# A change to a kernel

A Trainium2 kernel in Tile. Each change is traced through the code before it is run; then its result is given, and at the end why.

## The inputs

From the reference program:

~~~python
D_MODEL = 1024
BATCH = 1
SEQ = 1024
DEPTH = 1
DEC_BATCH = 1
DEC_SEQ = 32
PAST_LEN = 512
CHUNK = 64
N_HEADS = 16
HEAD_DIM = 64
ATTN_WIDTH = N_HEADS * HEAD_DIM
CONV_WIDTH = D_MODEL
CONV_K = 31
CONV_HIST = CONV_K - 1
Q_BLOCK = 128
EPS = 1e-6
OFF_Q = 0
OFF_K = OFF_Q + ATTN_WIDTH
OFF_V = OFF_K + ATTN_WIDTH
OFF_F = OFF_V + ATTN_WIDTH
OFF_GA = OFF_F + N_HEADS
OFF_UA = OFF_GA + ATTN_WIDTH
OFF_UB = OFF_UA + CONV_WIDTH
OFF_GB = OFF_UB + CONV_WIDTH
OFF_MA = OFF_GB + CONV_WIDTH
OFF_MB = OFF_MA + D_MODEL
IN_WIDTH = OFF_MB + D_MODEL
kernel_name = "fox_conformer_gated_hybrid_step"
_drawn_inputs = setup_inputs
def setup_inputs(seed: int = 0) -> dict:
    key = jax.random.key(seed)
    ks = jax.random.split(key, 20)
    nrm = lambda k, shape, scale: jax.random.normal(k, shape, jnp.float32) * scale
    return {
        "x_prompt": nrm(ks[0], (BATCH, SEQ, D_MODEL), 1.0),
        "x_sample": nrm(ks[1], (DEC_BATCH, DEC_SEQ, D_MODEL), 1.0),
        "cache_k": nrm(ks[2], (DEPTH, DEC_BATCH, PAST_LEN, N_HEADS, HEAD_DIM), 1.0),
        "cache_v": nrm(ks[3], (DEPTH, DEC_BATCH, PAST_LEN, N_HEADS, HEAD_DIM), 1.0),
        "cache_logf": jax.nn.log_sigmoid(nrm(ks[4], (DEPTH, DEC_BATCH, PAST_LEN, N_HEADS), 1.0) + 2.5),
        "state_conv": nrm(ks[5], (DEPTH, DEC_BATCH, CONV_HIST, CONV_WIDTH), 0.5),
        "norm_g": 1.0 + nrm(ks[6], (DEPTH, D_MODEL), 0.02),
        "w_in": nrm(ks[7], (DEPTH, D_MODEL, IN_WIDTH), D_MODEL ** -0.5),
        "b_f": jax.random.uniform(ks[8], (DEPTH, N_HEADS), jnp.float32, 1.0, 4.0),
        "q_g": 1.0 + nrm(ks[9], (DEPTH, HEAD_DIM), 0.02),
        "k_g": 1.0 + nrm(ks[10], (DEPTH, HEAD_DIM), 0.02),
        "w_dw": nrm(ks[11], (DEPTH, CONV_K, CONV_WIDTH), CONV_K ** -0.5),
        "b_dw": nrm(ks[12], (DEPTH, CONV_WIDTH), 0.02),
        "ln_g": 1.0 + nrm(ks[13], (DEPTH, CONV_WIDTH), 0.02),
        "ln_b": nrm(ks[14], (DEPTH, CONV_WIDTH), 0.02),
        "w_pa": nrm(ks[15], (DEPTH, ATTN_WIDTH, D_MODEL), ATTN_WIDTH ** -0.5),
        "w_pb": nrm(ks[16], (DEPTH, CONV_WIDTH, D_MODEL), CONV_WIDTH ** -0.5),
        "w_out": nrm(ks[17], (DEPTH, D_MODEL, D_MODEL), D_MODEL ** -0.5),
    }
def setup_inputs(seed=0):
    import zlib
    import numpy as np
    out = dict(_drawn_inputs(seed))
    spreads = {}
    factors = {'cache_logf': 6.42, 'q_g': 8.0, 'b_dw': 7.667, 'ln_g': 8.0, 'ln_b': 8.0}
    for name, (base, spread) in spreads.items():
        noise = np.random.default_rng([zlib.crc32(name.encode()), seed]).standard_normal(out[name].shape)
        drawn = base * np.exp(spread * noise) if base else spread * noise
        out[name] = __import__('jax').numpy.asarray(drawn.astype(out[name].dtype))
    for name, factor in factors.items():
        out[name] = (out[name] * factor).astype(out[name].dtype)
    return out
~~~

## The kernel

This version passes the check below. Parts that the changes do not touch are left out, as marked.

~~~python
from contextlib import ExitStack
import numpy as np
import concourse.bass as bass
import concourse.tile as tile
from concourse import mybir
F32 = mybir.dt.float32
F32R = mybir.dt.float32r
BF16 = mybir.dt.bfloat16
AF = mybir.ActivationFunctionType
ALU = mybir.AluOpType
AX = mybir.AxisListType
D = 1024
T = 1024
TS = 32
TT = T + TS
PAST = 512
H = 16
HD = 64
KT = 8
CH = 352
KC = 31
EPS = 1e-6
UW = 30 + T + 30 + TS
CW = T + 30 + TS
LNO = ((0,), (1, 2), (3,), (4, 5), (6,), (7,), ())
LNEXP = "natural_log_exp_and_others"
NFILL = 22
R_U, R_V, R_QK, R_G, R_A = 0.25, 0.17, 0.19, 0.27, 0.12
NWARM = 46
SAT = (2, 6, 10, 14)
SKEYS = PAST + TS
VC = 260
GROUPS = ("ua", "ub", "ga", "ma", "k", "q", "gb", "mb")
OUTW = ("pb", "pa", "out")
WIDX = {(g, f): i * 8 + f for i, g in enumerate(GROUPS + OUTW) for f in range(8)}
V_NG, V_BDW, V_LNG, V_LNB, V_QG, V_KG, V_WDW, V_BF = 0, 8, 16, 24, 32, 33, 34, 282
NV = 298
C_ID, C_CM, C_SM, C_BO, C_KM = 0, 128, 256, 288, 416
NCST = 544
WSP = ((0, 3), (3, 6), (6, 8))
XCH = ((0, 256), (256, 384), (640, 416))
def build(tc, xT, xt, wv, wf, ckT, cv, clT, stT, vec, cst, yT, kT, vO, lfO, cpT, csT):
    nc = tc.nc
    es = ExitStack()
    PS = bass.MemoryType.PSUM
    def pool(name, bufs=1, stack=es, **kw):
        return stack.enter_context(tc.tile_pool(name=name, bufs=bufs, reuse_waits="tile", **kw))
    dram = es.enter_context(tc.tile_pool(name="scr", bufs=1, space=bass.MemoryType.DRAM))
    s_q = dram.tile([2, D, T], F32, name="s_q")
    s_k = dram.tile([2, D, T], F32, name="s_k")
    s_v = dram.tile([8, 128, D], F32, name="s_v")
    s_vs = dram.tile([TS, D], F32, name="s_vs")
    s_aq = dram.tile([H, 8, T], F32, name="s_aq")
    s_ak = dram.tile([H, 8, T], F32, name="s_ak")
    s_cs = dram.tile([H, SKEYS], F32, name="s_cs")
    s_g = {g: dram.tile([8, 128, TT], F32, name=f"s_{g}") for g in ("ma", "mb", "ga", "gb")}
    s_ya = dram.tile([8, 128, TT], F32, name="s_ya")
    s_y = dram.tile([8, 128, TT], F32, name="s_y")
    s_o = dram.tile([8, 128, TT], F32, name="s_o")
    s_m = dram.tile([128, TT], F32, name="s_m")
# ... lines 61 to 63 left out
    mean = lnp.tile([128, TT], F32, name="mean")
    rstd = lnp.tile([128, TT], F32, name="rstd")
    rawp = [wp]
    def f32(ap):
        return ap.bitcast(F32)
    def load_raw(key, offset=2000):
        with tc.high_priority(offset=offset):
            rawp.append(rawp.pop(0))
            raw = rawp[-1].tile([128, KT, 128], F32, name="raw", tag="raw", bufs=1)
            nc.sync.dma_start(raw, wf[WIDX[key]])
        return raw
    def split_w(raw, offset=2000):
        with tc.high_priority(offset=offset):
            wh = wp.tile([128, KT, 128], F32R, name="wh", tag="wh")
            sides["wh"] = nc.scalar.copy(wh, raw)
            wl = wp.tile([128, KT, 128], F32R, name="wl", tag="wl")
            for k0, k1 in WSP:
                nc.gpsimd.tensor_sub(wl[:, k0:k1, :], raw[:, k0:k1, :], f32(wh[:, k0:k1, :]))
        return wh, wl
    def mms(ps, w, rh, rl, sl, kts=range(KT), first=True, last=True):
        wh, wl = w
        n, N = 0, 3 * len(kts)
        for kt in kts:
            for a, b in ((wh, rh), (wl, rh), (wh, rl)):
                nc.tensor.matmul(ps, a[:, kt, :], b(kt, sl), start=(first and n == 0), stop=(last and n == N - 1))
                n += 1
    def csl(c):
        return slice(c * CH, (c + 1) * CH)
    late = []
    chores = []
    sides = {}
    pace = {"tick": 0, "n": 0, "rate": 0.0, "credit": 0.0}
    def later(n, fn):
        pace["n"] += 1
        late.append((pace["tick"] + n, pace["n"], fn))
        late.sort(key=lambda e: e[:2])
    def beat():
# ... lines 101 to 105 left out
        while pace["credit"] >= 0 and (taps or chores):
            if chores:
                cost, fn = chores.pop(0)
                fn()
            else:
                cost = taps.pop(0)() or 1.0
            pace["credit"] -= cost
    plan = []
    split = {}
    def fetch():
        if plan:
            key = plan.pop(0)
            if not plan:
                rawp[:] = [wp]
            split[key] = split_v(key[1]) if key[0] == "v" else split_w(load_raw(key))
    def steps(key, rh, rl, pspool, evac):
        w = split.pop(key) if key in split else split_w(load_raw(key))
        for c in range(3):
            ps = pspool.tile([128, CH], F32, name="pj", tag="pj")
# ... lines 125 to 131 left out
            with tc.high_priority(offset=4000):
                evac(c, csl(c), ps)
            yield True
    def proj(*a):
        for _ in steps(*a):
            pass
    xp = pool("xp")
    xh = xp.tile([128, KT, TT], F32R, name="xh", tag="h")
    xl = xp.tile([128, KT, TT], F32R, name="xl", tag="l")
    X = lambda kt, sl: xh[:, kt, sl]
    XL = lambda kt, sl: xl[:, kt, sl]
    sg = pool("sg")
    def t352(name, bufs):
        return sg.tile([128, CH], F32, name=name, tag=name, bufs=bufs)
# ... lines 146 to 148 left out
    class Banks:
        n = 0
        def tile(self, *a, **k):
            self.n += 1
            return (pq if self.n % 5 == 4 else pjA).tile(*a, **k)
# ... lines 154 to 162 left out
    def pump(n):
        for _ in range(min(n, len(taps))):
            taps.pop(0)()
    PCS = ((0, T, 0), (T + 30, TS, T))
    def shift_of(y):
        shift = cvp.tile([128, TT], F32, name="shift", bufs=1)
        ones = cvp.tile([128, 128], F32R, name="ones", bufs=1)
        nc.gpsimd.memset(f32(ones), 1.0)
        yr = vp.tile([128, CW], F32R, name="yr", bufs=1)
        nc.scalar.copy(yr, y)
        later(5, lambda: shift_sums(ones, yr, shift))
    def shift_sums(ones, yr, shift):
        with tc.high_priority(offset=3000):
            for c in range(3):
                pm = st.tile([128, 512], F32, name="psh", tag="st")
                for a, b in pieces(c * CH, CH):
                    o = slice(b.start - 30, b.stop - 30)
                    nc.tensor.matmul(pm[:, a], ones, yr[:, o], start=True, stop=True)
                nc.scalar.mul(shift[:, csl(c)], pm[:, :CH], 1.0 / 128)
        nc.sync.dma_start(s_m, shift)
        sides["shift"] = shift
        taps[:0] = sums(0)
    def kept(f, y):
        nc.sync.dma_start(s_y[f, :, :T], y[:, :T])
        nc.sync.dma_start(s_y[f, :, T:], y[:, T + 30:])
    def from_shift(f, y):
        shift = sides["shift"]
        for o, n, a in PCS:
            nc.vector.tensor_sub(y[:, o:o + n], y[:, o:o + n], shift[:, a:a + n])
    def into_sums(f, y):
        for o, n, a in PCS:
            if f == 0:
                nc.vector.tensor_copy(mean[:, a:a + n], y[:, o:o + n])
            else:
                nc.vector.tensor_add(mean[:, a:a + n], mean[:, a:a + n], y[:, o:o + n])
        with tc.issue_after(sides["wh"].ins):
            nc.scalar.activation(y, y, AF.Square)
        eng = nc.vector if f == 6 else nc.gpsimd
        for o, n, a in PCS:
            if f == 0:
                eng.tensor_copy(rstd[:, a:a + n], y[:, o:o + n])
            else:
                eng.tensor_add(rstd[:, a:a + n], rstd[:, a:a + n], y[:, o:o + n])
        if f == 7:
            sides["ready"] = True
    def sums(f):
        return [lambda: from_shift(f, sides["y", f]), lambda: into_sums(f, sides["y", f])]
    def conv_taps(f):
        u = us.pop(f)
        def tap(i):
            w = vec_t[:, V_WDW + f * KC + i:V_WDW + f * KC + i + 1]
            if i == 0:
                y = sides["y", f] = cvt[0].tile([128, CW], F32, name="y", tag="y")
                nc.scalar.activation(y, u[:, 0:CW], AF.Identity, bias=vcol(V_BDW, f), scale=w)
                return 0.1
            y = sides["y", f]
            t = nc.vector.scalar_tensor_tensor(y, u[:, i:i + CW], w, y, op0=ALU.mult, op1=ALU.add)
            if f == 7:
                tc.keep_in_program_order(t)
            if i == KC - 1:
                kept(f, y)
        items = [lambda i=i: tap(i) for i in range(KC)]
        if f == 7:
            taps.extend(pend + items)
            pend.clear()
        else:
            taps.extend(items[:4] + pend + items[4:])
            pend[:] = sums(f) if f else []
    def pieces(o, n):
        if o + n <= T:
            return ((slice(0, n), slice(30 + o, 30 + o + n)),)
        return ((slice(0, T - o), slice(30 + o, 30 + T)), (slice(T - o, n), slice(60 + T, 60 + T + TS)))
    def u_tile(f):
        if f > 2:
            pump(len(taps) - 66)
        u = us[f] = cvt[0].tile([128, UW], F32, name="u", tag="u", bufs=3 if f < 7 else 1)
        nc.gpsimd.memset(u[:, 0:30], 0.0)
        nc.sync.dma_start(u[:, 30 + T:60 + T], stT[f])
        return u
    def u_done(f):
        u = us[f]
        nc.sync.dma_start(cpT[f], u[:, T:T + 30])
        nc.sync.dma_start(csT[f], u[:, 62 + T:62 + T + 30])
        conv_taps(f)
    def u_steps(f, pj):
        u = u_tile(f)
        def ev_ub(c, sl, ps):
            for a, b in pieces(c * CH, CH):
                nc.scalar.copy(u[:, b], ps[:, a])
            if c == 2:
                for b in (slice(30, 30 + T), slice(60 + T, 60 + T + TS)):
                    sides["sigmoid"] = nc.scalar.activation(u[:, b], u[:, b], AF.Sigmoid)
        def ev_ua(c, sl, ps):
            for a, b in pieces(c * CH, CH):
                nc.vector.tensor_mul(u[:, b], ps[:, a], u[:, b])
# ... lines 258 to 261 left out
    def u_proj(*a, **k):
        for _ in u_steps(*a, **k):
            pass
    xi = ExitStack()
    xip = pool("xip", 1, stack=xi, side="right")
    vec_t = cp.tile([128, NV], F32, name="vec_t")
    cst_t = xip.tile([128, NCST], F32, name="cst_t")
    xtok = {}
    def load_tok(t):
        r = min(128, TT - 128 * t)
        xtok[t] = xip.tile([128, D], F32, name="xtok", tag="xtok", bufs=9)
        if r < 128:
            nc.gpsimd.memset(xtok[t], 0.0)
        nc.sync.dma_start(xtok[t][:r], xt[128 * t:128 * t + r, :])
    order = ExitStack()
    E = mybir.EngineType
    order.enter_context(tc.manual_schedule(engines={E.PE, E.DVE, E.Activation}))
    raws = [xip.tile([128, KT, 128], F32, name="raw0", tag="raw0", bufs=2) for _ in range(2)]
    with tc.high_priority(offset=9000):
# ... lines 281 to 289 left out
        idle = xip.tile([128, CH], F32R, name="idle")
        nc.vector.memset(f32(idle), 0.0)
        warm = tr.tile([128, 512], F32, name="warm", tag="tr")
        for i in range(NWARM):
            nc.tensor.matmul(warm[:, :256], idle[:, :128], idle[:, :256], start=(i == 0), stop=(i == NWARM - 1))
    def vcol(base, f):
        return vec_t[:, base + f:base + f + 1]
    eps_t = cp.tile([128, 1], F32, name="eps_t")
    nc.vector.memset(eps_t, EPS)
    ident = cp.tile([128, 128], F32, name="ident")
    smask = cp.tile([128, TS], F32, name="smask")
    kmask = cp.tile([128, 128], F32, name="kmask")
    bones = cp.tile([128, 128], F32R, name="bones", tag="ob")
    qg8 = cp.tile([128, 1], F32, name="qg8")
    qs_t = cp.tile([128, 8, TS], F32, name="qs_t")
    ks_t = cp.tile([128, 8, TS], F32, name="ks_t")
    os_t = cp.tile([128, 8, TS], F32, name="os_t")
    rs9 = cp.tile([128, 9], F32, name="rs9")
    cq = cp.tile([128, 4], F32, name="cq")
    nc.vector.memset(rs9, 1.0)
    nc.scalar.preload_act_table_set(LNEXP)
    def newton(out, v, y):
        nc.vector.tensor_mul(out, y, y)
        nc.vector.scalar_tensor_tensor(out, out, -0.5, v, op0=ALU.mult, op1=ALU.mult)
        return nc.vector.scalar_tensor_tensor(out, out, 1.5, y, op0=ALU.add, op1=ALU.mult)
    half = slice(0, D // 2), slice(D // 2, D)
    rows = lambda t: min(128, TT - 128 * t)
    def squares(t, act=True, sl=slice(0, D), acc=None):
        r = rows(t)
        acc = rs9[:r, t:t + 1] if acc is None else acc
        sq = xip.tile([128, D], F32, name="sq", tag="sq", bufs=2)[:r, sl]
        x = xtok[t][:r, sl]
        if act:
            nc.scalar.activation(sq, x, AF.Square, accum_out=acc)
        else:
            nc.vector.scalar_tensor_tensor(sq, x, 1.0, x, op0=ALU.mult, op1=ALU.mult, accum_out=acc)
    def root(t0, nt):
        rs = rs9[:, t0:t0 + nt]
        v, y = [xip.tile([128, 4], F32, name=f"n4{i}", tag=f"n4{i}", bufs=2)[:, :nt] for i in range(2)]
        nc.vector.tensor_scalar(v, rs, 1.0 / D, EPS, op0=ALU.mult, op1=ALU.add)
        nc.scalar.activation(y, v, AF.Ln)
        nc.scalar.activation(y, y, AF.Exp, scale=-0.5)
        return lambda: newton(rs, v, y)
    def scale(t, h, pool=False):
        r = rows(t)
        x, f = xtok[t][:r, half[h]], rs9[:r, t:t + 1]
        if pool:
            nc.gpsimd.tensor_scalar(x, x, f, 1.0, op0=ALU.mult, op1=ALU.mult)
        else:
            nc.vector.tensor_scalar(x, x, f, None, op0=ALU.mult)
    behind = []
    def x_split(c, ws, u, jobs, ahead={}):
        o, n = XCH[c]
        sl = slice(o, o + n)
        pss = [pj.tile([128, 512], F32, name="pj", tag="pj") for _ in range(2)]
        def project(kt):
            for w, ps in zip(ws, pss):
                mms(ps[:, :n], w, X, XL, sl, range(kt, kt + 1), kt == 0, kt == KT - 1)
            if kt == KT - 1:
                for a, b in pieces(o, n):
                    nc.scalar.copy(u[:, b], pss[0][:, a])
                nc.vector.tensor_copy(ua0[:, sl], pss[1][:, :n])
                if c == 2:
                    for o2, n2, a2 in PCS:
                        b = slice(30 + o2, 30 + o2 + n2)
                        nc.scalar.activation(u[:, b], u[:, b], AF.Sigmoid)
                        nc.vector.tensor_mul(u[:, b], ua0[:, a2:a2 + n2], u[:, b])
        for kt in range(KT):
            pt = tr.tile([128, 512], F32, name="ptx", tag="tr") if kt % 3 == 2 else st.tile([128, 512], F32, name="ptx", tag="st")
            for j in range((n + 127) // 128):
                nc.tensor.transpose(pt[:, 128 * j:128 * j + 128],
                                    xtok[o // 128 + j][:, 128 * kt:128 * kt + 128], ident)
            nc.scalar.mul(xh[:, kt, sl], pt[:, :n], vcol(V_NG, kt))
# ... lines 363 to 374 left out
    ua0 = xip.tile([128, TT], F32, name="ua0")
    ws0 = [[xip.tile([128, KT, 128], F32R, name=a, tag=a, bufs=2) for a in ("wh0", "wl0")] for _ in range(2)]
    def high(i, p):
        ks = slice(*WSP[p])
        nc.scalar.copy(ws0[i][0][:, ks, :], raws[i][:, ks, :])
    def low(i, p, eng):
        ks = slice(*WSP[p])
        eng.tensor_sub(ws0[i][1][:, ks, :], raws[i][:, ks, :], f32(ws0[i][0][:, ks, :]))
    part = cp.tile([128, 1], F32, name="part")
    squares(0)
    squares(1, sl=half[0])
    squares(1, False, half[1], part)
    nc.vector.tensor_add(rs9[:, 1:2], rs9[:, 1:2], part)
    step = root(0, 2)
    high(0, 0)
    step()
    scale(0, 0)
    scale(1, 0, True)
    scale(1, 1, True)
    scale(0, 1)
    high(1, 0)
    low(0, 0, nc.vector)
    steps_of = {}
    def rooted(t0, nt):
        steps_of[t0] = root(t0, nt)
    def consts():
        nc.vector.tensor_copy(smask, cst_t[:, C_SM:C_SM + TS])
        nc.vector.tensor_copy(kmask, cst_t[:, C_KM:C_KM + 128])
        nc.vector.tensor_copy(bones, cst_t[:, C_BO:C_BO + 128])
        nc.vector.tensor_scalar(qg8, vec_t[:, V_QG:V_QG + 1], 0.125, None, op0=ALU.mult)
# ... lines 405 to 410 left out
    V, G = nc.vector, nc.gpsimd
    x_split(0, ws0, u0, {
        0: [lambda: low(1, 0, V), lambda: high(0, 1), lambda: low(0, 1, G)],
        1: [lambda: high(1, 1), lambda: low(1, 1, V), lambda: high(0, 2), lambda: low(0, 2, G)],
        2: [lambda: high(1, 2), lambda: low(1, 2, G), lambda: squares(2), lambda: squares(4, False)],
        3: [lambda: squares(3, sl=half[0]), lambda: squares(3, False, half[1], part),
            lambda: V.tensor_add(rs9[:, 3:4], rs9[:, 3:4], part)],
        4: [lambda: rooted(2, 3)],
        5: [lambda: scale(2, 0), lambda: scale(3, 0, True), lambda: scale(4, 0)],
        6: [lambda: scale(3, 1, True), lambda: scale(2, 1)],
        7: [lambda: scale(4, 1)]}, {5: lambda: steps_of[2]()})
    x_split(1, ws0, u0, {
        0: [lambda: squares(5), lambda: squares(6, False)],
        1: [lambda: squares(7)],
        2: [lambda: squares(8), lambda: rooted(5, 4)],
        4: [lambda: steps_of[5](), lambda: scale(5, 0), lambda: scale(6, 0, True)],
        5: [lambda: scale(7, 0), lambda: scale(8, 0), lambda: scale(6, 1, True)],
        6: [lambda: scale(5, 1), lambda: scale(7, 1)],
        7: [lambda: scale(8, 1)]})
# ... lines 430 to 441 left out
    z = zp.tile([128, 9, H], F32, name="z")
# ... lines 443 to 445 left out
    xsm = vp.tile([128, KT, TS], F32, name="xsm", bufs=1)
    nc.vector.tensor_add(xsm, f32(xh[:, :, T:]), f32(xl[:, :, T:]))
    def split_v(c):
        wh2, wl2, raws2 = [], [], []
        for hf in range(2):
            with tc.high_priority(offset=1500):
                raw = vp.tile([128, 4, VC], F32, name="vraw", tag="vraw", bufs=2)
                nc.sync.dma_start(raw, wv[c, :, hf * 4:hf * 4 + 4, :])
                wh = vp.tile([128, 4, VC], F32R, name="vwh", tag="vwh", bufs=4)
                nc.scalar.copy(wh, raw)
                wl = vp.tile([128, 4, VC], F32R, name="vwl", tag="vwl", bufs=4)
                for k in (0, 2):
                    nc.gpsimd.tensor_sub(wl[:, k:k + 2, :], raw[:, k:k + 2, :], f32(wh[:, k:k + 2, :]))
            wh2.append(wh)
            wl2.append(wl)
            raws2.append(raw)
        def running():
            ps = pj.tile([128, 512], F32, name="pjs", tag="pj")
            for n in range(2):
                for j in range(4):
                    nc.tensor.matmul(ps[32 * j:32 * j + 32, :VC], xsm[:, 2 * j + n, :],
                                     raws2[j // 2][:, (2 * j + n) % 4, :], start=(n == 0), stop=(n == 1))
            pace["credit"] -= 1.3
            later(4, lambda: gathered(ps))
        def gathered(ps):
            v4 = vp.tile([TS, 4, VC], F32, name="v4", tag="v4", bufs=1)
            for j in range(4):
                nc.scalar.copy(v4[:, j, :], ps[32 * j:32 * j + 32, :VC])
            vs = vp.tile([TS, VC], F32, name="vs", tag="vs", bufs=1)
            nc.vector.tensor_reduce(vs, v4.rearrange("p j n -> p n j"), axis=AX.X, op=ALU.add)
            nc.vector.tensor_copy(z[:TS, 8, 4 * c:4 * c + 4], vs[:, 256:])
            nc.sync.dma_start(vO[T:, 256 * c:256 * c + 256], vs[:, :256])
            nc.sync.dma_start(s_vs[:, 256 * c:256 * c + 256], vs[:, :256])
# ... lines 479 to 482 left out
    for c in range(4):
# ... lines 484 to 488 left out
            def shifted():
                shift_of(sides["y", 0])
# ... lines 491 to 493 left out
        for t in range(8):
            ps = pj.tile([128, 512], F32, name="pjv", tag="pj")
            n = 0
            for kt in range(KT):
                sl = slice(t * 128, t * 128 + 128)
                wh, wl = wh2[kt // 4][:, kt % 4, :], wl2[kt // 4][:, kt % 4, :]
                for a, b in ((xh[:, kt, sl], wh), (xl[:, kt, sl], wh), (xh[:, kt, sl], wl)):
                    nc.tensor.matmul(ps[:, :VC], a, b, start=(n == 0), stop=(n == 23))
                    n += 1
                beat()
            if t == 2:
                fetch()
            vf = vp.tile([128, 256], F32, name="vf", tag="vf", bufs=6)
            nc.scalar.copy(vf, ps[:, :256])
            nc.scalar.copy(z[:, t, 4 * c:4 * c + 4], ps[:, 256:260])
            nc.sync.dma_start(vO[t * 128:t * 128 + 128, 256 * c:256 * c + 256], vf)
            nc.sync.dma_start(s_v[t, :, 256 * c:256 * c + 256], vf)
    pvw.close()
    fp = pool("fp", 1, stack=pv, side="right")
    NZ = 9 * H
    zf = z.rearrange("p a b -> p (a b)")
    def small(name):
        return fp.tile([128, NZ], F32, name=name, tag=name)
    lf = fp.tile([128, 9, H], F32, name="lf")
    lfs = lf, lf.rearrange("p a b -> p (a b)")
    def log_sigmoid():
        lf, lff = lfs
        az, ee, s2, ac = small("az"), small("ee"), small("s2"), small("ac")
        V = nc.vector
# ... lines 523 to 541 left out
    def forget_sums():
        lfT = fp.tile([H, TT], F32, name="lfT")
        def turned(c):
            pt = tr.tile([128, 512], F32, name="ptr", tag="tr")
            for t in range(4 * c, min(4 * c + 4, 9)):
                r = 128 if t < 8 else TS
                nc.tensor.transpose(pt[:H, (t % 4) * 128:(t % 4) * 128 + r], lf[:r, t, :], ident[:r, :r])
            w = min(512, TT - c * 512)
            chores.append((0.4, lambda: nc.vector.tensor_copy(lfT[:, c * 512:c * 512 + w], pt[:H, :w])))
            if c == 2:
                forget_rows(lfT)
        for c in range(3):
            later(14 * c + 8, lambda c=c: turned(c))
    def forget_rows(lfT):
        on16 = fp.tile([H, T], F32R, name="on16")
        nc.gpsimd.memset(f32(on16), 1.0)
        ls = fp.tile([H, SKEYS], F32, name="ls")
        nc.sync.dma_start(ls[:, :PAST], clT)
        cc = fp.tile([H, T], F32, name="cc")
        csm = fp.tile([H, SKEYS], F32, name="csm")
        ch, cl, nch, ncl = [fp.tile([H, T], F32R, name=n) for n in ("ch", "cl", "nch", "ncl")]
        V = nc.vector
# ... lines 564 to 573 left out
        def out():
            nc.gpsimd.memset(cc, 0.0)
            for dst, rows in ((s_aq, (cc,) * 4 + (on16, on16, ch, cl)), (s_ak, (on16,) * 4 + (nch, ncl, on16, on16))):
                for i, rw in enumerate(rows):
                    nc.sync.dma_start(dst[:, i, :], rw if rw is cc else f32(rw))
            for h in range(H):
                nc.sync.dma_start(cq[32 * (h % 4):32 * (h % 4) + 32, h // 4:h // 4 + 1],
                                  s_cs[h, PAST:].rearrange("(n o) -> n o", o=1))
# ... lines 582 to 584 left out
    def qk(g, f):
        gv, dst, smp = (vec_t[:, V_KG:V_KG + 1], s_k, ks_t) if g == "k" else (qg8, s_q, qs_t)
        qn = tp.tile([128, TT], F32, name="qn", tag="qn")
        def ev(c, sl, ps):
            sqf = tp.tile([128, CH], F32, name="sqf", tag="sqf")
            sqh = tp.tile([128, CH], F32R, name="sqh", tag="sqh", bufs=3)
            sql = tp.tile([128, CH], F32R, name="sql", tag="sql", bufs=3)
            nc.scalar.activation(sqf, ps, AF.Square)
            nc.scalar.copy(sqh, sqf)
            def low():
                nc.vector.tensor_sub(sql, sqf, f32(sqh))
            later(2, low)
            later(11, lambda: root(c, sl, ps, sqh, sql))
        def root(c, sl, ps, sqh, sql):
            pm = st.tile([128, 512], F32, name="pst", tag="st")
            nc.tensor.matmul(pm[:, :CH], bones, sqh, start=True, stop=False)
            nc.tensor.matmul(pm[:, :CH], bones, sql, start=False, stop=True)
            ri = tp.tile([128, CH], F32, name="ri", tag="ri")
            nc.scalar.activation(ri, pm[:, :CH], AF.Ln, bias=eps_t, scale=1.0 / HD)
            nc.scalar.activation(ri, ri, AF.Exp, scale=-0.5)
            def scaled():
                nc.vector.scalar_tensor_tensor(qn[:, sl], ps, gv, ri, op0=ALU.mult, op1=ALU.mult)
                later(6, lambda: out(c))
            later(4, scaled)
        def out(c):
            n = CH if c < 2 else T - 2 * CH
            o = slice(c * CH, c * CH + n)
            qh = tp.tile([128, CH], F32R, name="qh", tag="qh")
            ql = tp.tile([128, CH], F32R, name="ql", tag="ql")
            nc.scalar.copy(qh[:, :n], qn[:, o])
            nc.gpsimd.tensor_sub(ql[:, :n], qn[:, o], f32(qh[:, :n]))
            nc.sync.dma_start(dst[0, f * 128:(f + 1) * 128, o], f32(qh[:, :n]))
            nc.sync.dma_start(dst[1, f * 128:(f + 1) * 128, o], f32(ql[:, :n]))
            if c == 2:
                if g == "k":
                    nc.sync.dma_start(kT[f], qn)
                nc.gpsimd.tensor_scalar(smp[:, f, :], qn[:, T:TT], 1.0, 1.0, op0=ALU.mult, op1=ALU.mult)
        proj((g, f), X, XL, pj, ev)
    def tables_again(last="sigmoid"):
        t = nc.scalar.preload_act_table_set(LNEXP)
        tc.add_manual_dep(t.ins, sides[last].ins.name,
                          mybir.DependencyInfo(mybir.DependencyClass.NoSync, mybir.DependencyReason.DATA),
                          reason="tables behind another's")
        sides["tables"] = t
# ... lines 629 to 641 left out
    def gate_steps(g, f, pj):
        def ev(c, sl, ps):
            t = t352("t", 3)
            if g == "ga":
                sides["silu"] = nc.scalar.activation(t, ps, AF.Silu)
            else:
                nc.scalar.copy(t, ps)
            nc.sync.dma_start(s_g[g][f, :, sl], t)
        return steps((g, f), X, XL, pj, ev)
    class Head:
        def __init__(self, h):
            self.h = h
        def load(self):
            h = self.h
            self.q = [hp.tile([n, T], F32R, name=a, tag=a) for a, n in (("QA", 72), ("QB", 128), ("KA", 72),
                                                                        ("KB", 128))]
            QA, QB, KA, KB = self.q
            hs = slice(64 * h, 64 * h + 64)
            nc.sync.dma_start(f32(QA[0:64]), s_q[0, hs, :])
            nc.sync.dma_start(f32(QA[64:72]), s_aq[h])
# ... lines 662 to 667 left out
            if h % 2 == 0:
                self.V = heads[h + 1].V = hp.tile([128, 8, 128], F32, name="V", tag="V")
# ... lines 670 to 701 left out
    def filler():
        for n in range(NFILL):
            yield from gate_steps(*fills.pop(0), opening if n < 2 else pq)
    class Opening:
        n = 0
        def tile(self, shape, dt, **k):
            self.n += 1
            if self.n == 2:
                return psT.tile([128, 512], dt, name="pj", tag="T")[:, :CH]
            if self.n == 4:
                return psS.tile([128, 1, 512], dt, name="pj", tag="S1")[:, 0, :CH]
            return pq.tile(shape, dt, **k)
    opening = Opening()
    flow = filler()
    def fill(n):
        for _ in range(n):
            next(flow, None)
    class Sample:
        def __init__(self, g):
            self.g = g
        def load(self):
            g = self.g
            self.kc = kc = ap.tile([128, 2, PAST], F32, name="kc", tag="kc", bufs=1)
            nc.sync.dma_start(kc, ckT[2 * g:2 * g + 2].rearrange("a p n -> p a n"))
            self.vc = vc = ap.tile([128, 4, 256], F32, name="vc", tag="ot")
            nc.sync.dma_start(vc, cv[:, :, 256 * g:256 * g + 256])
            self.pf = pf = ap.tile([128, SKEYS], F32, name="pf", tag="pf", bufs=1)
            for j in range(4):
                nc.sync.dma_start(pf[32 * j:32 * j + 32, :], s_cs[4 * g + j:4 * g + j + 1, :].broadcast_to([32, SKEYS]))
        def scores(self):
            g, kc, pf = self.g, self.kc, self.pf
            ps = [psT.tile([128, 512], F32, name="psR", tag="T") for _ in range(2)]
            for j in range(4):
                rows = slice(64 * (j % 2), 64 * (j % 2) + 64)
                q = qs_t[rows, 2 * g + j // 2, :]
                nc.tensor.matmul(ps[0][32 * j:32 * j + 32, :], q, kc[rows, j // 2, :], start=True, stop=True)
                nc.tensor.matmul(ps[1][32 * j:32 * j + 32, :TS], q, ks_t[rows, 2 * g + j // 2, :],
                                 start=True, stop=True)
            nc.vector.scalar_tensor_tensor(pf[:, :PAST], ps[0], cq[:, g:g + 1], pf[:, :PAST],
                                           op0=ALU.add, op1=ALU.subtract)
            nc.vector.scalar_tensor_tensor(pf[:, PAST:], ps[1][:, :TS], cq[:, g:g + 1], pf[:, PAST:],
                                           op0=ALU.add, op1=ALU.subtract)
            nc.vector.tensor_add(pf[:, PAST:], pf[:, PAST:], smask)
            nm = ap.tile([128, 3], F32, name="nm", tag="nm", bufs=6)
            nc.vector.tensor_reduce(nm[:, 0:1], pf, axis=AX.X, op=ALU.max, negate=True)
            nc.scalar.activation(pf, pf, AF.Exp, bias=nm[:, 0:1], accum_out=nm[:, 1:2])
            nc.vector.reciprocal(nm[:, 2:3], nm[:, 1:2])
            nc.vector.tensor_scalar(pf, pf, nm[:, 2:3], None, op0=ALU.mult)
        def turn(self):
            pf = self.pf
            self.pts = pts = ap.tile([128, 7, 128], F32, name="pts", tag="kc", bufs=1)
            g = self.g
            self.vn = pts[:TS, 5:7, :].rearrange("p a n -> p (a n)")
            nc.sync.dma_start(pts[:TS, 5:7, :], s_vs[:, 256 * g:256 * g + 256].rearrange("p (a n) -> p a n", a=2))
            pt = psT.tile([128, 512], F32, name="ptr2", tag="T")
            for b in range(4):
                nc.tensor.transpose(pt[:, 128 * b:128 * b + 128], pf[:, 128 * b:128 * b + 128], ident)
            nc.scalar.copy(pts[:, 0:4, :], pt.rearrange("p (b q) -> p b q", b=4))
            pt = psT.tile([128, 512], F32, name="ptr2", tag="T")
            nc.tensor.transpose(pt[:TS, :128], pf[:, PAST:], ident)
            nc.scalar.copy(pts[:TS, 4, :], pt[:TS, :128])
        def values(self):
            vc, vn, pts, g = self.vc, self.vn, self.pts, self.g
            po = psT.tile([128, 512], F32, name="po", tag="T")
            for p in range(2):
                for b in range(5):
                    for j in (2 * p, 2 * p + 1):
                        o = po[64 * (j % 2):64 * (j % 2) + 64, 32 * p:32 * p + 32]
                        js, qs = slice(64 * j, 64 * j + 64), slice(32 * j, 32 * j + 32)
                        v, t = (vc[:, b, js], pts[:, b, qs]) if b < 4 else (vn[:, js], pts[:TS, 4, qs])
                        nc.tensor.matmul(o, v, t, start=(b == 0), stop=(b == 4))
            nc.vector.tensor_copy(os_t[:, 2 * g:2 * g + 2, :], po[:, :64].rearrange("p (a n) -> p a n", a=2))
    class Attend:
        def __init__(self, head):
            self.head, self.acc, self.nm = head, {}, {}
        def most(self, i):
            QA, _, KA, _ = self.head.q
            nk = (i + 1) * 128
            nb = 1 if nk <= 512 else 2
            ps = psS.tile([128, nb, 512], F32, name="psS", tag="S" if nb == 2 else "S1")
            w = nk // nb
            for b in range(nb):
                nc.tensor.matmul(ps[:, b, :w], QA[:, i * 128:i * 128 + 128], KA[:, b * w:b * w + w],
                                 start=True, stop=True)
            r = i % 4
            if r == 0:
                self.nm[i // 4] = ap.tile([128, 4], F32, name="nm4", tag="nm4", bufs=4)
            nm = self.nm[i // 4]
            nc.vector.tensor_tensor_reduce(ps[:, :nb, :w], ps[:, :nb, :w],
                                           wmask[:, T - nk:].rearrange("p (b n) -> p b n", b=nb), -1.0, 1e30,
                                           op0=ALU.add, op1=ALU.min, accum_out=nm[:, r:r + 1])
        def least(self, c):
            pt = psT.tile([128, 512], F32, name="pm", tag="T")
            nc.tensor.transpose(pt[:4, :128], self.nm[c], ident)
            nc.vector.tensor_mul(self.head.q[0][64:68, 512 * c:512 * c + 512].rearrange("p (b n) -> p b n", b=4),
                                 pt[:4, :128].unsqueeze(1).broadcast_to([4, 4, 128]),
                                 ident[:4, :4].unsqueeze(2).broadcast_to([4, 4, 128]))
        def weights(self, c, j):
            QA, QB, KA, KB = self.head.q
            ps = psT.tile([128, 512], F32, name="psT", tag="T")
            q0 = max(0, 128 * (j - 4 * c))
            ks, qs = slice(128 * j, 128 * j + 128), slice(512 * c + q0, 512 * c + 512)
            nc.tensor.matmul(ps[:, q0:], KB[:, ks], QB[:, qs], start=True, stop=False)
            nc.tensor.matmul(ps[:, q0:], KA[:, ks], QA[:, qs], start=False, stop=True)
            if j >= 4 * c:
                diag = ps[:, q0:q0 + 128]
                nc.vector.tensor_add(diag, diag, kmask)
            p = PT[c]
            with tc.issue_after(sides["tables"].ins):
                sides['weights'] = nc.scalar.activation(p[:, j, q0:], ps[:, q0:], AF.Exp)
            if j == 1:
                self.acc[c] = ap.tile([128, 512], F32, name="acc", tag=f"acc{c}{self.head.h % 2}", bufs=1)
                nc.gpsimd.tensor_add(self.acc[c], p[:, 0, :], p[:, 1, :])
            elif j:
                a = self.acc[c]
                nc.gpsimd.tensor_add(a[:, q0:], a[:, q0:], p[:, j, q0:])
        def values(self, c):
            e = self.head.h % 2
            V, ot, p = self.head.V, self.head.ot, PT[c]
            hd = slice(64 * e, 64 * e + 64)
            njb = 4 * c + 4
            po = psT.tile([128, 512], F32, name="po", tag="T")
            for j in range(0, njb, 2):
                q0 = 256 if j == njb - 2 else 0
                for o in range(2):
                    nc.tensor.matmul(po[64 * o:64 * o + 64, q0:], V[:, j + o, hd], p[:, j + o, q0:],
                                     start=(j == 0), stop=(j == njb - 2), skip_group_check=True)
            osl = slice(c * 512, c * 512 + 512)
            own = slice(64 * e, 64 * e + 64)
            oth = slice(64 - 64 * e, 128 - 64 * e)
            nc.scalar.copy(ot[own, osl], po[oth, :])
            nc.vector.tensor_add(ot[own, osl], ot[own, osl], po[own, :])
        def sums(self, other):
            four = [(c, e, a.acc[c]) for c in range(2) for e, a in enumerate((other, self))]
            pl = psT.tile([128, 512], F32, name="pl", tag="T")
            for i, (c, e, acc) in enumerate(four):
                nc.tensor.matmul(pl[32 * i:32 * i + 32, :], ones_f[:, 0:32], acc, start=True, stop=True)
            ln = self.acc[0]
            nc.scalar.activation(ln, pl, AF.Ln)
            self.g = ap.tile([128, T], F32, name="ga", tag="kc", bufs=1)
            nc.sync.dma_start(self.g, s_g["ga"][self.head.h // 2, :, :T])
            ot = self.head.ot
            rs = self.acc[1], ap.tile([128, 512], F32, name="rs", tag="rs", bufs=1)
            yield
            for i, (c, e, acc) in enumerate(four):
                for u in range(2):
                    q = 64 * e + 32 * u
                    with tc.issue_after(sides["weights"].ins):
                        nc.scalar.activation(rs[c][q:q + 32, :], ln[32 * i:32 * i + 32, :], AF.Exp, scale=-1.0)
                if e:
                    nc.gpsimd.tensor_mul(rs[c], rs[c], self.g[:, c * 512:c * 512 + 512])
                yield
            for c in range(2):
                osl = slice(c * 512, c * 512 + 512)
                nc.vector.tensor_mul(ot[:, osl], ot[:, osl], rs[c])
                if c == 0:
                    yield
            nc.sync.dma_start(s_o[self.head.h // 2, :, :T], ot)
    PT = [ap.tile([128, 4 * n, 512], F32, name=f"pt{n}", bufs=1) for n in (1, 2)]
    for n, pt_ in enumerate(PT):
        for j in range(4 * n, 4 * n + 4, 2):
            nc.gpsimd.memset(pt_[:, j + 1, 128 * (j % 4):128 * (j % 4) + 128], 0.0)
    att = [Attend(h) for h in heads]
    cmask = ap.tile([128, 128], F32, name="cmask", tag="kc", bufs=1)
    nc.sync.dma_start(cmask, cst[:, C_CM:C_CM + 128])
    wmask = ap.tile([128, T], mybir.dt.bfloat16, name="wmask", bufs=1)
    nc.gpsimd.memset(wmask[:, :T - 128], 0.0)
    nc.gpsimd.tensor_copy(wmask[:, T - 128:], cmask)
    sample = {4 * h + 4: Sample(g) for g, h in enumerate(SAT)}
    def over_channels(acc, put):
        for c in range(3):
            pm = psT.tile([128, 512], F32, name="psn", tag="T")
            nc.tensor.matmul(pm[:, :CH], ones_f, acc[:, csl(c)], start=True, stop=True)
            put(csl(c), pm[:, :CH])
            yield
    def layernorm():
        shift = sides["shift"]
        for _ in range(4):
            yield
        yield from over_channels(mean, lambda sl, ps: nc.scalar.mul(mean[:, sl], ps, 1.0 / D))
        def put(sl, ps):
            t = t352("t", 3)
            nc.scalar.activation(t, mean[:, sl], AF.Square)
            nc.vector.scalar_tensor_tensor(rstd[:, sl], ps, 1.0 / D, t, op0=ALU.mult, op1=ALU.subtract)
            nc.vector.tensor_add(mean[:, sl], mean[:, sl], shift[:, sl])
            nc.vector.tensor_scalar(rstd[:, sl], rstd[:, sl], EPS, None, op0=ALU.add)
        yield from over_channels(rstd, put)
        for c in range(6):
            sl = slice(c * CH // 2, c * CH // 2 + CH // 2)
            v, y = rstd[:, sl], t352("t", 3)[:, :CH // 2]
            nc.scalar.activation(y, v, AF.Ln)
            nc.scalar.activation(y, y, AF.Exp, scale=-0.5)
            yield
            w = t352("t", 3)[:, :CH // 2]
            nc.vector.tensor_copy(w, v)
            newton(v, w, y)
            yield
    ones_f = cp.tile([128, 128], F32, name="ones_f", tag="ob")
    nc.vector.memset(ones_f, 1.0)
    ln = layernorm()
    sides["shift"] = ap.tile([128, TT], F32, name="shift", bufs=1)
    nc.sync.dma_start(sides["shift"], s_m)
    heads[1].load()
    def most(h, *js):
        if h < H:
            for j in js:
                att[h].most(j)
    for j in range(4):
        most(0, 4 + j, j)
        fill(8 if j == 3 else 4)
    att[0].least(0)
    att[0].least(1)
    fill(8)
    norm = iter(())
    for h in range(H):
        a = att[h]
        b = att[h + 1] if h + 1 < H else None
        if h % 2 == 0:
            a.head.ot = b.head.ot = ap.tile([128, T], F32, name="ot", tag="ot", bufs=2)
        for s in range(4):
            k = 4 * h + s
            if k + 3 in sample:
                sample[k + 3].load()
            if s == 0:
                if h:
                    last = att[h - 1]
                    last.values(0)
                    last.values(1)
                    if h % 2 == 0:
                        norm = last.sums(att[h - 2])
                        next(norm)
                    a.least(1)
                fill(4)
                for j in range(4):
                    a.weights(0, j)
                next(norm, None)
                fill(4)
                next(norm, None)
            elif s == 1:
                if k - 1 in sample:
                    sample[k - 1].scores()
                a.weights(1, 0)
                most(h + 1, 0)
                fill(2)
                a.weights(1, 1)
                most(h + 1, 1)
                most(h + 1, 4)
                next(norm, None)
                fill(2)
                a.weights(1, 2)
                a.weights(1, 3)
                most(h + 1, 2)
                next(norm, None)
                fill(4)
                next(norm, None)
            elif s == 2:
                most(h + 1, 3)
                most(h + 1, 5)
                next(norm, None)
                fill(2)
                if k - 2 in sample:
                    sample[k - 2].turn()
# ... lines 964 to 970 left out
                fill(2)
            else:
                if k - 3 in sample:
                    sample[k - 3].values()
# ... lines 975 to 995 left out
    ah = pap.tile([128, KT, TT], F32R, name="ah", tag="h")
    al = pap.tile([128, KT, TT], F32R, name="al", tag="l")
    class Banks3:
        n = 0
        def tile(self, *a, **k):
            self.n += 1
            return (pq if self.n % 8 == 0 else pj3).tile(*a, **k)
# ... lines 1003 to 1006 left out
    def big(name):
        return bg.tile([128, TT], F32, name=name, tag="big")
    gs = sg2.tile([128, 8, TS], F32, name="gs", bufs=1)
    nc.sync.dma_start(gs, s_g["ga"][:, :, T:].rearrange("f p n -> p f n"))
    nc.vector.tensor_mul(os_t, os_t, gs)
    def a_half(f):
        a = big("a3")
        nc.sync.dma_start(a[:, :T], s_o[f, :, :T])
        nc.vector.tensor_copy(a[:, T:], os_t[:, f, :])
        nc.scalar.copy(ah[:, f, :], a)
        nc.vector.tensor_sub(al[:, f, :], a, f32(ah[:, f, :]))
    chl = []
    def ln_out(f):
# ... lines 1020 to 1027 left out
        if not chl:
            chl.append(xp.tile([128, KT, TT], F32R, name="c_h", tag="h"))
            chl.append(xp.tile([128, KT, TT], F32R, name="c_l", tag="l"))
        nc.scalar.copy(chl[0][:, f, :], y)
        nc.gpsimd.tensor_sub(chl[1][:, f, :], y, f32(chl[0][:, f, :]))
    def last_gate():
        for _ in gate_steps(*fills.pop(0), pj3):
            pass
# ... lines 1036 to 1040 left out
    def ln_step(f):
        for g in LNO[f - 1]:
            ln_out(g)
    def outproj(g, rh, rl, mk, between=lambda f: None):
# ... lines 1045 to 1047 left out
        pss = [pjC.tile([128, CH], F32, name="pj", tag="pj") for _ in range(3)]
# ... lines 1049 to 1060 left out
    def mk_pa(f):
        sma = [sg2.tile([128, CH], F32, name="sma", tag="sma") for _ in range(3)]
        for c in range(3):
            nc.sync.dma_start(sma[c], s_g["ma"][f, :, csl(c)])
            with tc.issue_after(sides["wh"].ins):
                nc.scalar.activation(sma[c], sma[c], AF.Tanh, scale=0.5)
        def ev(c, sl, ps):
            nc.vector.scalar_tensor_tensor(sma[c], sma[c], 1.0, ps, op0=ALU.add, op1=ALU.mult)
            nc.sync.dma_start(s_ya[f, :, sl], sma[c])
        return ev
    outproj("pa", lambda kt, sl: ah[:, kt, sl], lambda kt, sl: al[:, kt, sl], mk_pa, ln_step)
    ch_, cl_ = chl
    mh = pap.tile([128, KT, TT], F32R, name="mh", tag="h")
    ml = pap.tile([128, KT, TT], F32R, name="ml", tag="l")
    def mk_pb(f):
        smb = big("smb")
        nc.sync.dma_start(smb, s_g["mb"][f])
        nc.scalar.activation(smb, smb, AF.Tanh, scale=0.5)
        ya = big("ya")
        nc.sync.dma_start(ya, s_ya[f])
        def ev(c, sl, ps):
            nc.vector.scalar_tensor_tensor(smb[:, sl], smb[:, sl], 1.0, ps, op0=ALU.add, op1=ALU.mult)
            nc.vector.tensor_add(smb[:, sl], smb[:, sl], ya[:, sl])
            nc.scalar.copy(mh[:, f, sl], smb[:, sl])
            nc.gpsimd.tensor_sub(ml[:, f, sl], smb[:, sl], f32(mh[:, f, sl]))
        return ev
    outproj("pb", lambda kt, sl: ch_[:, kt, sl], lambda kt, sl: cl_[:, kt, sl], mk_pb)
    def mk_out(f):
        xres = big("xres")
        nc.sync.dma_start(xres, xT[:, f, :])
        def ev(c, sl, ps):
            nc.vector.scalar_tensor_tensor(xres[:, sl], ps, 0.5, xres[:, sl], op0=ALU.mult, op1=ALU.add)
            nc.sync.dma_start(yT[f, :, sl], xres[:, sl])
        return ev
# ... lines 1095 to 1097 left out
_SHAPES = {
# ... lines 1099 to 1101 left out
def layouts(x_prompt, x_sample, cache_k, cache_v, cache_logf, state_conv, norm_g, w_in, b_f, q_g, k_g,
# ... lines 1103 to 1108 left out
    W = a["w_in"][0]
    off = {"q": 0, "k": D, "v": 2 * D, "f": 3 * D, "ga": 3 * D + H, "ua": 4 * D + H, "ub": 5 * D + H,
           "gb": 6 * D + H, "ma": 7 * D + H, "mb": 8 * D + H}
    def tiles(w):
        return w.reshape(8, 128, 8, 128).transpose(2, 1, 0, 3)
# ... lines 1114 to 1122 left out
    def cols(v):
        return v.reshape(8, 128).T
    vec = c(np.concatenate([
        cols(a["norm_g"][0]), cols(a["b_dw"][0]), cols(a["ln_g"][0]), cols(a["ln_b"][0]),
        np.tile(a["q_g"][0], 2)[:, None], np.tile(a["k_g"][0], 2)[:, None],
# ... lines 1128 to 1140 left out
def unlayout(o):
    def tok(a):
        return np.asarray(a).reshape(D, TT).T
# ... lines 1144 to 1148 left out
    C = np.ascontiguousarray
# ... lines 1150 to 1154 left out
def kernel(**inputs):
    import concourse.bacc as _bacc
    from concourse.bass_utils import run_bass_kernel_spmd as _run
    nc = _bacc.Bacc("TRN2", target_bir_lowering=False, num_devices=1)
    ins = layouts(**inputs)
    aps = {k: nc.dram_tensor(k, a.shape, F32, kind="ExternalInput").ap() for k, a in ins.items()}
    for k, s in _SHAPES.items():
        aps[k] = nc.dram_tensor(k, s, F32, kind="ExternalOutput").ap()
    with tile.TileContext(nc, schedule_with_timeline_sim=True) as tc:
        build(tc, **aps)
    r = _run(nc, [ins], core_ids=[0])
    return unlayout(r.results[0])
~~~

## The check

Each version is built for the chip and then run in the instruction-level simulator with its race detector on. The run must end, and the outputs must be finite and agree with the reference within bounds. A version can fail by a data race, a semaphore race, a deadlock, NaN or inf, wrong values, a read of memory that it has not written, or a refusal by the build. The simulator fills memory that was never written with NaN and refuses most reads of bytes that still belong to an earlier tile. Tile gives a tile its slot at its first write; tiles of one tag take their slots in the order in which the code first writes them, while other ready work may be reordered; a deadlock over slots is found when the kernel is built.

## Change 1, to the kernel above

~~~diff
--- before.py
+++ after.py
@@ -819,18 +819,19 @@
             e = self.head.h % 2
             V, ot, p = self.head.V, self.head.ot, PT[c]
             hd = slice(64 * e, 64 * e + 64)
-            njb = 4 * c + 4
+            d = 4 * c
             po = psT.tile([128, 512], F32, name="po", tag="T")
-            for j in range(0, njb, 2):
-                q0 = 256 if j == njb - 2 else 0
-                for o in range(2):
-                    nc.tensor.matmul(po[64 * o:64 * o + 64, q0:], V[:, j + o, hd], p[:, j + o, q0:],
-                                     start=(j == 0), stop=(j == njb - 2), skip_group_check=True)
-            osl = slice(c * 512, c * 512 + 512)
             own = slice(64 * e, 64 * e + 64)
             oth = slice(64 - 64 * e, 128 - 64 * e)
-            nc.scalar.copy(ot[own, osl], po[oth, :])
-            nc.vector.tensor_add(ot[own, osl], ot[own, osl], po[own, :])
+            turns = [(j, own if j % 2 else oth, 0) for j in range(d)]
+            turns += [(d, oth, 0), (d + 1, own, 128), (d + 2, own, 256), (d + 3, oth, 384)]
+            for j, half, q0 in turns:
+                nc.tensor.matmul(po[half, q0:], V[:, j, hd], p[:, j, q0:],
+                                 start=(j < 2), stop=(j in (d + 2, d + 3)), skip_group_check=True)
+            q0 = 0 if c else 128
+            o = c * 512
+            nc.scalar.copy(ot[own, o:o + 512], po[oth, :])
+            nc.vector.tensor_add(ot[own, o + q0:o + 512], ot[own, o + q0:o + 512], po[own, q0:])
         def sums(self, other):
             four = [(c, e, a.acc[c]) for c in range(2) for e, a in enumerate((other, self))]
             pl = psT.tile([128, 512], F32, name="pl", tag="T")
@@ -858,9 +859,6 @@
                     yield
             nc.sync.dma_start(s_o[self.head.h // 2, :, :T], ot)
     PT = [ap.tile([128, 4 * n, 512], F32, name=f"pt{n}", bufs=1) for n in (1, 2)]
-    for n, pt_ in enumerate(PT):
-        for j in range(4 * n, 4 * n + 4, 2):
-            nc.gpsimd.memset(pt_[:, j + 1, 128 * (j % 4):128 * (j % 4) + 128], 0.0)
     att = [Attend(h) for h in heads]
     cmask = ap.tile([128, 128], F32, name="cmask", tag="kc", bufs=1)
     nc.sync.dma_start(cmask, cst[:, C_CM:C_CM + 128])
~~~

### Trace

1. The diff, hunk by hunk.
 - `values`, control: `njb` becomes `d = 4 * c`. The pair loop over `j, o` becomes a list `turns` of (key block, half of `po`, first column). Tile `po` keeps tag "T" in `psT`, one [128, 512] F32 bank.
 - `values`, matmuls: the output is `po[half, q0:]`, the operands `V[:, j, hd]` and `p[:, j, q0:]`, with `start=(j < 2)` and `stop=(j in (d + 2, d + 3))`.
 - `values`, evacuation: ScalarE copies `po[oth, :]` in full. VectorE adds `po[own, q0:]` with `q0 = 128` for c=0 and 0 for c=1.
 - After `PT`: the GpSimd memsets of `pt_[:, j + 1, 128 * (j % 4):...]` are removed. They touched tiles pt0 [128, 4, 512] and pt1 [128, 8, 512].

2. The turns for c=0. Here d=0 and the first list is empty. What remains is (0, oth, 0), (1, own, 128), (2, own, 256), (3, oth, 384).
 - In `oth`, j=0 has start=True and writes columns 0:512; j=3 accumulates on 384:512 with stop=True.
 - In `own`, j=1 has start=True on 128:512; j=2 accumulates on 256:512 with stop=True.
 - Columns 0:128 of `own` receive nothing. Are they read? The add takes `po[own, q0:]` with q0=128, so they are not. The copy takes `po[oth, :]`, which j=0 covered entirely. `ot[own, 0:512]` is written by the copy before the add touches 128:512, and the dependency through `ot` orders the two. Closed by `q0 = 0 if c else 128`.

3. The turns for c=1. Here d=4: (0, oth), (1, own), (2, oth), (3, own), all from column 0, then (4, oth, 0), (5, own, 128), (6, own, 256), (7, oth, 384).
 - j=0 and j=1 start their halves over all 512 columns; the others accumulate. Stops fall on 6 for `own` and 7 for `oth`, each the last of its half.
 - Every key block 0..7 occurs once, so the sum of halves is the full product. The evacuation uses q0=0, and both halves are complete.

4. Do two open groups in one bank clear each other's bits? The Trainium skill's PSUM page says that a start clears the bank only on the 32-partition quadrants the matmul writes. Each output is 64 partitions, at 0 or 64, so `own` and `oth` have separate quadrants. For c=0, j=1 starts after j=0 but in the other two quadrants. The K dimension is 128 rows, so no two row tiles share the bank. The bits of j=1 at columns 128:512 are set before j=2 adds at 256:512. This closes on `own = slice(64 * e, 64 * e + 64)` and its complement.

5. Operands of the new calls. `V[:, j, hd]` is [128, 64]; `p[:, j, q0:]` is [128, 512 - q0], at least 128 columns; the output is [64, 512 - q0]. The add has one PSUM input and one SBUF input, output and inputs on the same 64 partitions. ScalarE reads `oth` and writes `own`, as a 64-partition access from 0 or 64. All these are legal.

6. Are the columns of `p` that the matmuls now read written? `weights(c, j)` writes `p[:, j, q0:]` with `q0 = max(0, 128 * (j - 4 * c))`. For c=0 this gives 0, 128, 256, 384 for j=0..3. For c=1, j=0..4 give 0, and j=5, 6, 7 give 128, 256, 384. These match the turns exactly, so the matmuls no longer need the zeroed strips.

7. Who else reads the zeroed strips? By hand, the removed loop:
 - n=0, j=0: `pt0[:, 1, 0:128]`; j=2: `pt0[:, 3, 256:384]`.
 - n=1, j=4: `pt1[:, 5, 0:128]`; j=6: `pt1[:, 7, 256:384]`.
 
 The remaining readers of `p` are the GpSimd adds in `weights`. For j ≥ 2: `nc.gpsimd.tensor_add(a[:, q0:], a[:, q0:], p[:, j, q0:])`, limited to the written columns. For j=3 at c=0 that is 384:512; for j=5 at c=1, 128:512; for j=7, 384:512. None touches a strip.

8. The j=1 branch is different: `nc.gpsimd.tensor_add(self.acc[c], p[:, 0, :], p[:, 1, :])`. It carries no q0.
 - c=1, j=1: q0 = max(0, 128 * (1 - 4)) = 0, so block 1 is written over all 512 columns. Fine.
 - c=0, j=1: q0 = 128, so the activation just above writes only `p[:, 1, 128:512]`. The add reads `p[:, 1, 0:512]`, and columns 0:128 were supplied by the removed memset, 512 bytes per partition.
 
 Could any other printed line write `PT[0][:, 1, 0:128]`? The only writers of `PT` are the exponentials in `weights` (`p = PT[c]`) and the removed memset. For c=0, block 1 always begins at column 128, for every head. The lines after 964 and 975 that are left out lie in later parts of the head loop or after it; the first call of `a.weights(0, j)` is at h=0, s=0, before them.

9. What do those bytes hold? `PT` is a tile in pool `ap`, with bufs=1, allocated once and not rotated. If the bytes are fresh SBUF they were never written and hold the simulator's NaN. If the region was used by an earlier pool, such as those of the projection phase, they still belong to the earlier tile, and the read is refused. Which of the two depends on addresses not printed, but both are reads of bytes that the tile never wrote. Had the read been let through, `acc` columns 0:128 would feed `sums`, then Ln and Exp, and spoil the attention rows of the first 128 queries; that is downstream of the read.

10. Other effects of the removal. The first write to pt0 and pt1 is now the ScalarE exponential, so the slots are taken at that point. Each has its own name and bufs=1, so no rotating order changes. No explicit wait went with the memsets. Space is unchanged.

11. Weighing. The rewritten `values` is sound: columns, halves, start and stop flags, and evacuation agree. The memset's second consumer is the running sum at j=1, c=0, and it is met in the first head on every schedule. The forecast is a read of unwritten or foreign bytes of `PT[0][:, 1, 0:128]` by that `tensor_add`, with NaN in the output as the less likely label for the same fault.

Verdict before the run: it reads memory that it has not written, or goes out of bounds (chance of passing: 3 in 100).

### Result

The version read memory that it had not written, or went out of bounds.

~~~text
RuntimeError: Attempt to read data for sbuf tensor pt1_6451 (id: 606) accessed memory that's potentially conflicting with
  - u_4598 (line 238, 
~~~

## Trying a fix

Step 8 found it. `pt1_6451` (id 606) is `PT[0]`, because `f"pt{n}"` starts at n=1. `u_4598` is the earlier tile on those bytes; the cut "line 238" belongs to it. The j=1 sum must stop reading columns 0:128 of block 1; a restored memset would undo the change.

~~~diff
--- before.py
+++ after.py
@@ -812,5 +812,8 @@
             if j == 1:
                 self.acc[c] = ap.tile([128, 512], F32, name="acc", tag=f"acc{c}{self.head.h % 2}", bufs=1)
-                nc.gpsimd.tensor_add(self.acc[c], p[:, 0, :], p[:, 1, :])
+                a = self.acc[c]
+                if q0:
+                    nc.gpsimd.tensor_copy(a[:, :q0], p[:, 0, :q0])
+                nc.gpsimd.tensor_add(a[:, q0:], p[:, 0, q0:], p[:, 1, q0:])
             elif j:
                 a = self.acc[c]
~~~

For c=0 the copy fills `acc` columns 0:128 from block 0 and the add fills 128:512, so every column is written and no masked strip is read. For c=1, `q0` is 0 and the old add remains. No space is added, only one GpSimd copy per head, which now makes the first write to that `acc` tile. The remaining risk is a second fault in the rewritten `values`, whose columns and flags agree in steps 2 to 6. Chance of passing: 90 in 100.

The patched version passed the check.

The pass confirms that `weights` no longer reads foreign bytes and, in the simulator, that the rewritten `values` agrees; it settles nothing about the chip. The patch cures the fault and keeps the narrower matmuls of `values` and the removal of all four fills. Two phrases of the try go too far: "must stop reading" and "a restored memset would undo the change". Filling `PT[0][:, 1, 0:128]` alone would also serve, and would keep the new `values` and leave three of the four fills out (by the code).

## Why change 1 failed

The check refuses most reads of bytes that still belong to an earlier tile, that of a `tensor_add` among them, and that rule decides the case. The removed memset protected the j=1 sum: it owned and zeroed the strip that no exponential writes, so masked keys added nothing. The message does not name the reading instruction; the printed code leaves only that sum, and the patch, which alters nothing but its reads and writes, passed.

A chip would be harmed: leftover bytes would enter `acc` and so the softmax denominators of queries 0 to 127 (by the code, not run).

The trace in hindsight. The forecast was right. Step 8 decided it: `It carries no q0`, against an exponential that begins at column 128.

Steps 1, 7 and 10 misname the tiles. Step 1 has "tiles pt0 [128, 4, 512] and pt1 [128, 8, 512]"; `for n in (1, 2)` gives `pt1` for [128, 4, 512] and `pt2` for [128, 8, 512]. Step 7's `pt0[:, 1, 0:128]` is therefore in `pt1`. The shapes, strips and reader were right.

Step 9 left open fresh NaN or an earlier tile's bytes; the result settles it as those of `u`. The patched version supports steps 2 to 6, and step 7 apart from its tile names, in the simulator.

To carry over. When a change narrows one reader of a zero-filled strip and drops the fill, check every other reader of that tile, first-iteration branches included, for a full-width access to columns the producer skips.
